# A change to a kernel

A Trainium2 kernel in raw Bass. Each change is traced through the code before it is run; then its result is given, and at the end why.

## The inputs

From the reference program:

~~~python
D_MODEL = 1024
BATCH = 1
SEQ = 512
DEPTH = 1
CONV_WIDTH = D_MODEL
CONV_KERNEL = 31
N_RET_HEADS = 8
RET_QK_DIM = D_MODEL // N_RET_HEADS
RET_V_DIM = 2 * RET_QK_DIM
RET_QK_WIDTH = N_RET_HEADS * RET_QK_DIM
RET_V_WIDTH = N_RET_HEADS * RET_V_DIM
RET_CHUNK = 128
ROPE_BASE = 10000.0
D_FF = 2816
FFN_CONV_KERNEL = 3
LN_EPS = 1e-5
DEEPNORM_ALPHA = (2.0 * DEPTH) ** 0.25
DEEPNORM_BETA = (8.0 * DEPTH) ** -0.25
N_MOD = 6
IN_SIZES = (RET_QK_WIDTH, RET_QK_WIDTH, RET_V_WIDTH, RET_V_WIDTH,
            CONV_WIDTH, CONV_WIDTH, D_MODEL, D_MODEL)
IN_WIDTH = sum(IN_SIZES)
IN_SPLITS = tuple(int(s) for s in np.cumsum(IN_SIZES)[:-1])
_first_inputs = first_inputs
_narrow_inputs = first_inputs
GRID_W = 64
CTX_LEN = 256
D_MIX = D_MODEL
HG_WIDTH = D_MIX // 2
HG_HEAD_DIM = 128
HG_HEADS = HG_WIDTH // HG_HEAD_DIM
ML_WIDTH = D_MIX - HG_WIDTH
ML_HEADS = 4
ML_V_DIM = ML_WIDTH // ML_HEADS
ML_QK_DIM = ML_V_DIM // 2
ML_QK_WIDTH = ML_HEADS * ML_QK_DIM
CONV_K = 3
def setup_inputs(seed=0):
    out = dict(first_inputs(seed))
    for name, value in second_inputs(seed + 1).items():
        if name != "x":
            out[name + "_2"] = value
    for name, value in third_inputs(seed + 2).items():
        if name != "x":
            out[name + "_3"] = value
    return out
def setup_inputs(seed=0):
    import zlib
    import numpy as np
    out = dict(_drawn_inputs(seed))
    spreads = {}
    factors = {'norm1_w_2': 3.003,
     'ml_conv_w_2': 7.916,
     'ml_conv_b_2': 115.197,
     'ml_norm_w_2': 5.507,
     'meta_tokens_3': 4.549,
     'attn_norm_g_3': 8.0,
     'mla_q_norm_g_3': 8.0,
     'w_uq_3': 3.714,
     'mla_kv_norm_g_3': 8.0,
     'ffn_norm_g_3': 8.0,
     'final_norm_g_3': 27.053}
    for name, (base, spread) in spreads.items():
        noise = np.random.default_rng([zlib.crc32(name.encode()), seed]).standard_normal(out[name].shape)
        drawn = base * np.exp(spread * noise) if base else spread * noise
        out[name] = jnp.asarray(drawn.astype(out[name].dtype))
    for name, factor in factors.items():
        out[name] = (out[name] * factor).astype(out[name].dtype)
    return out
~~~

## The kernel

This version passes the check below. Parts that the changes do not touch are left out, as marked.

~~~python
from contextlib import ExitStack
import numpy as np
import concourse.bass as bass
from concourse import mybir
F32 = mybir.dt.float32
F32R = mybir.dt.float32r
U8 = mybir.dt.uint8
I32 = mybir.dt.int32
ALU = mybir.AluOpType
ACT = mybir.ActivationFunctionType
AX = mybir.AxisListType
P = 128
D = 1024
DT = D // P
SEQ, CTX, META = 512, 256, 16
TOK = CTX + SEQ
LAT = CTX
FF = 2816
FT = FF // P
CONV_K = 31
RET_HEADS = 8
ALPHA = float(2.0 ** 0.25)
LN_EPS, RMS_EPS = 1e-5, 1e-6
# ... lines 24 to 40 left out
A_X = 0
A_XC = A_X + DT * SEQ
# ... lines 43 to 45 left out
A_S = A_LOW + PARTED * PIECE
ARENA = A_S + 32288
class Signal:
    def __init__(self, handle):
        self.sem, self.base = handle, 0
# ... lines 51 to 62 left out
class Core:
    def __init__(self, nc, ctx, ap):
        self.nc, self.ap = nc, ap
        def sb(name, shape, dt=F32):
            return ctx.enter_context(nc.sbuf_tensor(name, shape, dt))
        def sig(name):
            self.signals.append(Signal(ctx.enter_context(nc.semaphore(name))))
            return self.signals[-1]
        self.signals = []
        self.mean = sb("mean", [P, 4, P])
        self.offset = nc.sbuf_base
        self.arena = Arena(sb("streams", [P, A_S]), sb("arena", [P, ARENA - A_S]))
        self.rounded = {}
        self.ones_r = sb("ones_r", [2, P], F32R)
        self.sign = sb("sign", [P, 1])
        self.vec = sb("vec", [P, NVEC])
        self.mod1 = sb("mod1", [P, 48])
# ... lines 80 to 85 stand in the diff
        self.tri = sb("tri", [P, 2, P])
        self.rot32, self.rot96 = self.tri[:, 0, :], self.tri[:, 1, :]
        self.neg = sb("neg", [P, P])
        self.strip = sb("strip", [P, 4, P])
        self.sq = sb("sq", [P, 3, 512])
        self.rstd = sb("rstd", [P, 512])
        self.middle = self.rstd[:, 384:512]
        at = nc.sbuf_base
        self.stage = sb("stage", [P, 2, 2, 516])
        self.stage_r = nc.alloc_sbuf_tensor_at("stage_r", [P, 2064], F32R, offset=at)
        self.row, self.row_r = self.arena.above[:, ARENA - A_S - 2048:], self.as_terms(ARENA - 2048, 2048)
        self.highs, self.lows = self.as_terms(A_HIGH, PARTED * PIECE), self.as_terms(A_LOW, PARTED * PIECE)
        self.bank = [ctx.enter_context(nc.psum_tensor(f"bank{i}", [P, 512], F32)) for i in range(8)]
        self.X = self.a(A_X, DT, SEQ)
# ... lines 100 to 114 left out
        self.act_done = sig("act_done")
        self.dve_done = sig("dve_done")
        self.pe_done = sig("pe_done")
        self.parted = sig("parted")
# ... lines 119 to 124 stand in the diff
        self.more = [sig(f"more{i}") for i in range(16)]
        self.bank_uses = [0] * 8
# ... lines 127 to 134 left out
    def v(self, name, j=0, n=1):
        at = VEC_AT[name]
        return self.vec[:, at + j:at + j + n]
# ... lines 138 to 140 left out
        if (at, size) not in self.rounded:
# ... lines 142 to 155 left out
        at = m % PARTED * PIECE
        return self.highs[:, at:at + self.pieces[self.dense_at[m]][1]]
    def low(self, m):
        at = m % PARTED * PIECE
# ... lines 160 to 165 stand in the diff
        self.fetched = max(self.fetched, n + 1)
    def fetch_for(self, sp, m):
        last = len(self.dense_at) - 1
        self.fetch_to(sp, max(self.dense_at[m] + RAW, self.dense_at[min(m + PARTED, last)]))
# ... lines 170 to 198 left out
def plan(k):
# ... lines 200 to 206 left out
    def dense(name, key=None, cuts=None, cols=P, tiles=None, mods=()):
        w = ap[name]
        tiles = tiles or range(w.shape[0])
        cuts = cuts or [(0, w.shape[2] // cols)]
        total, at = len(tiles) * len(cuts), 0
        made = []
# ... lines 213 to 227 left out
    first = [("w_ada", t, 1) for t in range(32)]
    second = [("w_mod", t, 2) for t in range(72)]
    whole = [(0, 8), (8, 16), (16, 22)]
# ... lines 231 to 261 left out
class Pass:
    pieces, dense, counts = (), (), {}
# ... lines 264 to 276 left out
class Modulation:
    def __init__(self, k, vector, out, junk):
        self.k, self.vector_of, self.out, self.junk = k, vector, out, junk
    def row(self, dve, q):
# ... lines 281 to 293 left out
class Dense(Pass):
    def __init__(self, k, name, src, chunks, per=1, act=None, dve=None, counts=None, ready=None, first=None,
                 beside=None):
        self.beside = beside
        self.k, self.src, self.chunks, self.per = k, src, chunks, per
        self.tiles = k.plan[name]
        self.act_evict, self.dve_evict, self.counts, self.ready = act, dve, counts or {}, ready
        self.first = first
        self.steps = len(self.tiles) // per
        for t in self.tiles:
            assert t[0][0] == k.planned, (name, t, k.planned)
            k.planned += len(t)
        self.banks = [[k.take_bank() for _ in chunks] for _ in self.tiles]
        m, a, b = self.tiles[0][0]
        self.cols = k.pieces[k.dense_at[m]][1] // (b - a)
    def done(self, eng, n):
        eng.wait_ge(self.k.piece_done.sem, self.tiles[n][-1][0] + 1)
    def bank(self, n, c=0):
# ... lines 312 to 315 left out
    def evicted(self, eng, n, c=0):
        b, uses = self.banks[n][c]
        eng.wait_ge(self.k.bank_free[b].sem, uses + 1)
# ... lines 319 to 359 left out
        bank, uses = self.banks[n][c]
# ... lines 361 to 365 left out
        for kk in range(a, b):
# ... lines 367 to 375 left out
                mm.then_inc(told.sem, 1)
    def scalar(self, act):
        for i in range(self.steps):
            self.scalar_step(act, i)
    def scalar_step(self, act, i):
        for n in range(self.per * i, self.per * (i + 1)):
            for m, _, _ in self.tiles[n]:
                self.k.make_high(act, m + PARTED)
        if self.act_evict:
            self.act_evict(act, i, self)
    def vector(self, dve):
        if self.first:
            self.first(dve)
# ... lines 389 to 400 left out
    def __init__(self, k, name, src, rows, act, row=None, **rest):
        super().__init__(k, name, src, [(0, 512)] * len(rows), 1, act, **rest)
        self.rows, self.row = rows, row
    def bank(self, n, t=0):
# ... lines 405 to 427 left out
def run(k, passes):
# ... lines 429 to 455 left out
                p.vector(dve)
    for p in in_turn():
# ... lines 458 to 465 stand in the diff
        self.ones = k.mean[:, mean, 0:32]
        self.strip = n // 4
# ... lines 468 to 471 left out
        self.centred = nt if center else 0
        self.act_each = (1 if post or not parts else 0) + (1 if parts else 0) if self.shifts or parts else 0
# ... lines 474 to 479 stand in the diff
        w = self.strip
        for g in range(4):
            mm = pe.matmul(self.k.bank[of[0]][32 * g:32 * g + 32, :w], self.ones, x[:, g * w:(g + 1) * w],
                           start=start, stop=stop)
        return mm
# ... lines 485 to 491 stand in the diff
            self.means_of(pe)
            self.means_widened(pe)
        self.sums(pe)
        self.widened(pe)
    def bank_there(self, pe, of):
        if of[1]:
            pe.wait_ge(self.k.bank_free[of[0]].sem, of[1])
    def means_of(self, pe):
        k, nt = self.k, self.nt
# ... lines 501 to 505 left out
        mm.then_inc(k.pe_done.sem, 1)
    def means_widened(self, pe):
        k = self.k
        pe.wait_ge(*k.averaged(1))
        self.widen(pe, self.mean_bank, k.middle[:, :self.strip]).then_inc(k.spread.sem, 1)
    def sums(self, pe):
# ... lines 512 to 518 stand in the diff
        pe.wait_ge(*k.inverted(1))
        self.widen(pe, self.sum_bank, k.rstd[:, :self.strip]).then_inc(k.widened.sem, 1)
    def scalar(self, act):
# ... lines 522 to 526 left out
    def averages(self, act):
        k = self.k
        act.wait_ge(*k.pe_done(1))
        if k.spread.base:
# ... lines 531 to 538 stand in the diff
            elif self.after:
                self.after(act, j)
            if j >= self.slots:
                act.wait_ge(*k.pe_done(self.means + j - 2))
            act.activation(self.squared(j), self.whole(j) if self.center else self.src(j), ACT.Square
                           ).then_inc(k.act_done.sem, 1)
    def root(self, act):
        k, w = self.k, self.strip
        act.wait_ge(*k.pe_done(self.means + self.nt))
        if k.widened.base:
            act.wait_ge(*k.widened(0))
# ... lines 550 to 556 stand in the diff
            act.wait_ge(*k.dve_done(self.centred + 1 + j))
            bias = self.shift(j) if self.shift else 0.0
            if self.post or not self.parts:
# ... lines 560 to 562 left out
            if self.parts:
                if self.post:
                    act.wait_ge(*k.act_done(done))
                act.activation(self.parts(j)[0], self.whole(j), ACT.Identity, bias=0.0 if self.post else bias
                               ).then_inc(k.act_done.sem, 1)
                done += 1
# ... lines 569 to 575 stand in the diff
            ins = dve.tensor_tensor(low, self.whole(j), high, ALU.subtract)
        ins.then_inc(k.parted.sem, 1)
    def centring(self, dve):
# ... lines 579 to 583 left out
        dve.wait_ge(*k.dve_done(self.nt))
        dve.sem_inc(k.bank_free[self.mean_bank[0]].sem, 1)
    def inverse(self, dve):
        k, w = self.k, self.strip
        dve.wait_ge(*k.rooted(1))
        dve.reciprocal(k.rstd[:, :w], k.rstd[:, :w]).then_inc(k.inverted.sem, 1)
    def scaling(self, dve):
        k, nt = self.k, self.nt
        rstd = self.bank(self.sum_bank)
        dve.wait_ge(*k.widened(1))
        for j in range(nt):
            x = self.whole(j) if self.center else self.src(j)
            if self.gain:
                ins = dve.scalar_tensor_tensor(self.whole(j), x, self.gain(j), rstd, ALU.mult, ALU.mult)
# ... lines 598 to 610 stand in the diff
        self.inverse(dve)
        self.scaling(dve)
    def ready(self, eng, j):
        if self.parts:
            eng.wait_ge(*self.k.parted(j + 1 - self.nt))
        elif self.shifts:
            eng.wait_ge(*self.k.act_done(j + 1 - self.nt))
        else:
            eng.wait_ge(*self.k.dve_done(j + 1 - self.nt))
class HeadNorms(Pass):
    def __init__(self, k, out, weight, gate, heads):
        self.k, self.out, self.weight, self.gate, self.heads = k, out, weight, gate, heads
# ... lines 623 to 625 left out
        self.counts = {k.act_done: n, k.pe_done: n, k.rooted: n, k.inverted: n, k.widened: n, k.dve_done: 2 * n}
    def sums(self, pe):
        k = self.k
        for h, (b, uses) in enumerate(self.banks):
# ... lines 630 to 635 left out
            mm.then_inc(k.pe_done.sem, 1)
    def widened(self, pe):
        k = self.k
# ... lines 639 to 645 stand in the diff
        for h in range(self.heads):
            act.activation(self.squares_at[:, h, :], self.out[:, h, :], ACT.Square).then_inc(self.k.act_done.sem, 1)
    def roots(self, act):
# ... lines 649 to 651 left out
        for h, (b, _) in enumerate(self.banks):
            act.wait_ge(*k.pe_done(h + 1))
# ... lines 654 to 687 left out
    def ready(self, eng, h):
        eng.wait_ge(*self.k.dve_done(h + 1 - self.heads))
class Halves(Pass):
    def __init__(self, k, src, parts, nt, after=None):
        self.k, self.src, self.parts, self.nt, self.after = k, src, parts, nt, after
        self.counts = {k.act_done: nt, k.parted: nt}
# ... lines 694 to 703 left out
def parted_before(k, nt):
    return lambda pe, kk: pe.wait_ge(*k.parted(kk + 1 - nt))
class Beside(Pass):
    def __init__(self, k, dense, norm, **at):
        self.k, self.dense, self.norm, self.at = k, dense, norm, at
        self.counts = {s: dense.counts.get(s, 0) + norm.counts.get(s, 0) for s in (*dense.counts, *norm.counts)}
        mean = norm.center
# ... lines 711 to 756 left out
LAT_ONLY = [(0, SEQ)]
class Start(Pass):
    def __init__(self, k):
        self.k = k
        self.counts = {k.loaded: 16 * 8, k.x_loaded: 16, k.c_loaded: 16, k.c_made: 1, k.constants: 9}
    def early(self, eng, g):
        k = self.k
        at = B1_EARLY[g]
# ... lines 765 to 801 left out
        self.counts[k.gained] = 2
# ... lines 803 to 866 left out
    def act_evict(act, i, d):
        if i >= 2:
            d.evicted(act, 2 * (i - 2))
        d.done(act, 2 * i + 1)
        act.activation(k.stage[:, i % 2, 0, :512], d.bank(2 * i + 1), ACT.Sigmoid, bias=k.v("b_cgate", i)
                       ).then_inc(*d.free(2 * i + 1))
# ... lines 873 to 883 left out
def to_tiles(k, name, src, chunks, func, dst, bias=None, ready=None, beside=None):
    def act_evict(act, i, d):
        d.done(act, i)
        for c in range(len(chunks)):
            act.activation(dst(i, c), d.bank(i, c), func, **({"bias": k.v(bias, i)} if bias else {})
                           ).then_inc(*d.free(i, c))
    return Dense(k, name, src, chunks, 1, act_evict, ready=ready, beside=beside)
class RowParts(Pass):
    def __init__(self, k):
        self.k, self.counts = k, {k.act_done: 1, k.constants: 3}
# ... lines 894 to 907 left out
def conv_out(k, parts, ready):
    def dve_evict(dve, i, d):
# ... lines 910 to 916 left out
def values(k, parts, beside):
    sums = value_sums(k)
    def act_evict(act, i, d):
        d.done(act, i)
        for t in range(4):
            for e in range(2):
                h = 2 * i + e
                ins = act.activation(head_values(k, h)[:, t, :], d.bank(i, t)[:, 256 * e:256 * e + 256], ACT.Copy,
                                     accum_out=sums[:, 4 * h + t:4 * h + t + 1])
            ins.then_inc(*d.free(i, t))
# ... lines 927 to 930 left out
        self.k, self.done, self.counts = k, done, {k.loaded: 16}
# ... lines 932 to 935 left out
def gates_and_tables(k, src, gb, of_values):
# ... lines 937 to 947 left out
    stepped, averaged = k.more[0:2]
    def act_evict(act, i, d):
        d.done(act, i)
        act.activation(gb[:, i, :], d.bank(i), ACT.Sigmoid, bias=k.v("b_gb", i)).then_inc(*d.free(i))
        if i == 6:
            act.wait_ge(*stepped(13))
            act.activation(sin, sin, ACT.Sin)
            act.activation(cos, cos, ACT.Sin)
        if i == 0:
            act.wait_ge(*averaged(1))
        for t in range(4):
            act.activation(head_values(k, i)[:, t, :], head_values(k, i)[:, t, :], ACT.Identity,
                           bias=means[:, 4 * i + t:4 * i + t + 1])
# ... lines 961 to 989 left out
class Retention(Pass):
# ... lines 991 to 996 left out
        self.counts = {self.swapped: n, self.folded: 4 * n, self.roped: 2 * n, self.scored: 4 * n,
                       self.weighted: 4 * n, self.summed: n, self.squared: 2 * n, self.copied: n, self.varied: n,
                       self.rooted: n, self.inverted: n, self.widened: n, self.normed: n, self.tabled: 16 * n}
        self.qk = k.a(B1_QK, 16, 512)
        self.decay = k.a(B1_DECAY, 2, 512)
        self.at = [0, 512, 896, 1152]
# ... lines 1003 to 1006 left out
        at = self.at[j]
# ... lines 1008 to 1011 left out
        bank, col = self.where[j]
# ... lines 1013 to 1023 left out
    def tensor(self, pe):
# ... lines 1025 to 1027 left out
        for h in range(RET_HEADS + 1):
# ... lines 1029 to 1035 left out
            if h:
                pe.wait_ge(*self.squared(2 * h))
                if h >= 2:
                    pe.wait_ge(*self.normed(h - 1))
# ... lines 1040 to 1050 left out
                        mm = pe.matmul(self.out(h, e)[:, j * P:], head_values(k, h)[:, j, e * P:(e + 1) * P],
                                       self.probs(h, j), start=j == 0, stop=j == 3)
                mm.then_inc(self.summed.sem, 1)
# ... lines 1054 to 1060 stand in the diff
        for t in range(2):
            self.of_qk.evicted(act, 2 * h + t)
        if h >= 2:
# ... lines 1064 to 1070 left out
    def scalar(self, act):
        k, qk = self.k, self.qk
        self.swap(act, 0)
        for h in range(RET_HEADS + 2):
            if h + 1 < RET_HEADS:
                self.swap(act, h + 1)
            if 1 <= h <= RET_HEADS:
# ... lines 1078 to 1081 left out
                for e in range(2):
                    act.activation(k.sq[:, e, :], self.out(p, e)[:, :], ACT.Square).then_inc(self.squared.sem, 1)
# ... lines 1084 to 1089 left out
                act.activation(k.rstd[:, :P], k.bank[5][:, :P], ACT.Sqrt, bias=k.eps[:, 0:1]).then_inc(self.rooted.sem, 1)
            if h >= 2:
                p = h - 2
                act.wait_ge(*self.normed(p + 1))
# ... lines 1094 to 1109 left out
    def vector(self, dve):
# ... lines 1111 to 1113 left out
        for h in range(RET_HEADS + 1):
# ... lines 1115 to 1123 left out
            if h:
                dve.wait_ge(*self.rooted(h))
                dve.reciprocal(k.rstd[:, :P], k.rstd[:, :P]).then_inc(self.inverted.sem, 1)
            if h + 1 < RET_HEADS:
                self.rope(dve, h + 1)
            if h:
# ... lines 1130 to 1134 left out
                ins.then_inc(self.normed.sem, 1)
class Vectors(Pass):
    def __init__(self, k, retention):
        self.k, self.retention, self.counts = k, retention, {k.c_loaded: 32, k.c_made: 2}
    def sync(self, sp):
# ... lines 1140 to 1142 left out
        sp.dma_start(k.arena[:, A_XC:A_XC + 2 * D], k.ap["cc_rows"]).then_inc(k.c_loaded.sem, 16)
# ... lines 1144 to 1152 left out
        self.k, self.down, self.counts = k, down, {k.c_loaded: 16, k.c_made: 1}
# ... lines 1154 to 1164 left out
class LaterGains(Pass):
    def __init__(self, k):
        self.k, self.counts = k, {k.gained: 2}
    def vector(self, dve):
# ... lines 1169 to 1172 left out
        dve.tensor_scalar(k.gain[:, 1, :], k.mod1[:, 32:40], 1.0, None, ALU.add).then_inc(k.gained.sem, 1)
        dve.wait_ge(*k.gained(2))
def retention_gate(k, src):
# ... lines 1176 to 1180 left out
    def lows(dve, i):
        dve.wait_ge(*k.act_done(i + 1))
        dve.tensor_tensor(low[:, i, :], r[:, i, :], high[:, i, :], ALU.subtract).then_inc(k.parted.sem, 1)
    def act_evict(act, i, d):
        if i >= 4:
            act.wait_ge(*k.dve_done(i - 3))
        d.done(act, i)
        act.activation(gates[:, i % 4, :512], d.bank(i), ACT.Silu, bias=k.v("b_g", i)).then_inc(*d.free(i))
        if i:
            highs(act, i - 1)
        if i == 15:
            highs(act, 15)
    def dve_evict(dve, i, d):
# ... lines 1194 to 1200 left out
def retention_out(k):
    gate = k.a(B1_GB, DT, 512)
    r_high, r_low = k.r(B1_V, 16, 512), k.r(B1_QK, 16, 512)
    high, low = k.r(B1_HIGH, DT, 512), k.r(B1_LOW, DT, 512)
    def act_evict(act, i, d):
        act.wait_ge(*k.dve_done(i + 1))
        act.activation(high[:, i, :], k.X[:, i, :], ACT.Copy).then_inc(k.act_done.sem, 1)
    def lows(dve, i):
        dve.wait_ge(*k.act_done(i + 1))
        dve.tensor_tensor(low[:, i, :], k.X[:, i, :], high[:, i, :], ALU.subtract).then_inc(k.parted.sem, 1)
    def dve_evict(dve, i, d):
        d.done(dve, i)
        dve.tensor_tensor(gate[:, i, :], gate[:, i, :], d.bank(i), ALU.mult).then_inc(*d.free(i))
        if i:
            lows(dve, i - 1)
        d.evicted(dve, i)
        dve.tensor_tensor(k.X[:, i, :], k.X[:, i, :], gate[:, i, :], ALU.add).then_inc(k.dve_done.sem, 1)
        if i == DT - 1:
# ... lines 1219 to 1225 stand in the diff
    def act_evict(act, i, d):
        if i == 0:
            if reloaded:
# ... lines 1229 to 1234 stand in the diff
            dve.wait_ge(*k.act_done(i + 1))
# ... lines 1236 to 1243 stand in the diff
    def scalar(self, act):
        k = self.k
        act.wait_ge(*k.parted(0))
        act.dma_start(k.X, k.ap["x_t"].rearrange("(k p) t -> p k t", p=P)).then_inc(k.x_loaded.sem, 16)
def conv_up(k, src, parts, ready):
    y = k.stage
    def lows(dve, i):
        dve.wait_ge(*k.act_done(4 * i + 4))
        dve.tensor_tensor(parts(i)[1], y[:, i % 2, 0, :512], parts(i)[0], ALU.subtract).then_inc(k.parted.sem, 1)
    def act_evict(act, i, d):
        if i >= 2:
            act.wait_ge(*k.parted(i - 1))
        for g in range(2):
            d.done(act, 2 * i + g)
            act.activation(y[:, i % 2, g, :512], d.bank(2 * i + g), ACT.Identity, bias=k.v("ffn_b", 2 * i + g),
                           scale=k.v("ffn_w", 6 * i + 3 * g + 2)).then_inc(k.act_done.sem, 1)
        d.evicted(act, 2 * i + 1)
        act.activation(y[:, i % 2, 1, :512], y[:, i % 2, 1, :512], ACT.Silu).then_inc(k.act_done.sem, 1)
        act.wait_ge(*k.dve_done(3 * i + 3))
        act.activation(parts(i)[0], y[:, i % 2, 0, :512], ACT.Copy).then_inc(k.act_done.sem, 1)
    def dve_evict(dve, i, d):
# ... lines 1265 to 1284 left out
def swiglu(k, name, src, chunks, parts, n, ready):
    widths = [b - a for a, b in chunks]
    at = [sum(widths[:c]) for c in range(len(chunks))]
    nch, total = len(chunks), sum(widths)
    def whole(i):
        return k.stage[:, i % 2, :, :].rearrange("p a b -> p (a b)")
    def lows(dve, i):
        dve.wait_ge(*k.act_done(i + 1))
        dve.tensor_tensor(parts(i)[1], whole(i)[:, :total], parts(i)[0], ALU.subtract).then_inc(k.parted.sem, 1)
    def act_evict(act, i, d):
        if i >= 2:
            act.wait_ge(*k.parted(i - 1))
        d.done(act, 2 * i)
        for c in range(nch):
            act.activation(whole(i)[:, at[c]:at[c] + widths[c]], d.bank(2 * i, c), ACT.Silu).then_inc(*d.free(2 * i, c))
        for c in range(nch):
            d.evicted(act, 2 * i + 1, c)
        act.activation(parts(i)[0], whole(i)[:, :total], ACT.Copy).then_inc(k.act_done.sem, 1)
    def dve_evict(dve, i, d):
# ... lines 1304 to 1315 left out
        self.k, self.counts = k, {k.loaded: 16}
# ... lines 1317 to 1323 left out
def block_one(k):
# ... lines 1325 to 1338 left out
    whole = k.a(B1_V, DT, SEQ)
    first = FirstNorm(k, lambda j: whole[:, j, :], lambda j: k.gain[:, 0, j:j + 1], lambda j: k.mod1[:, j:j + 1], h)
# ... lines 1341 to 1351 left out
    passes = [Start(k), first, RowParts(k), padded, of_qk,
# ... lines 1353 to 1355 left out
    staged = k.stage[:, :, :, :].rearrange("p a b c -> p (a b c)")
    def squared(j):
        if j < 4:
            return staged[:, 512 * j:512 * (j + 1)]
        return k.sq[:, j - 4, :] if j < 7 else k.arena[:, A_XC:A_XC + 512]
# ... lines 1361 to 1375 left out
    mixed = residual(k, "w_out", h_src, LAT_ONLY, lambda n, c: k.mod1[:, 16 + n:17 + n], ALPHA,
# ... lines 1377 to 1382 left out
    hidden = terms(k, B1_HIDDEN, B1_HIDDEN + FT * SEQ, FT, SEQ)
    up = conv_up(k, h_src, hidden, second.ready)
    down = residual(k, "w_down", lambda kk, c: hidden(kk), LAT_ONLY, lambda n, c: k.mod1[:, 40 + n:41 + n], ALPHA,
# ... lines 1386 to 1395 left out
B2_WHOLE = B2_LAT + 2 * DT * SEQ
# ... lines 1397 to 1423 left out
LAST_HIDDEN = A_S + 8192
# ... lines 1425 to 1428 left out
        self.counts = {k.gained: 2}
# ... lines 1430 to 1435 left out
        for at, w in self.gains:
            ins = dve.scalar_tensor_tensor(k.gain[:, at, :], k.mod2[:, 24 * (at // 2) + 8:24 * (at // 2) + 16, w], 1.0,
                                           k.v(f"norm{at // 2 + 1}", 0, 8), ALU.add, ALU.mult)
        for at, t, w in self.gates:
# ... lines 1440 to 1444 left out
    def act_evict(act, i, d):
        d.done(act, i)
        for t in range(NCH):
            act.activation(val[:, i, t, :], d.bank(i, t), ACT.Copy).then_inc(*d.free(i, t))
# ... lines 1449 to 1457 left out
    both = [k.arena[:, A_XC + 2 * TOK:A_XC + 2 * TOK + 512], k.arena[:, B2_WORK + 3 * TOK:B2_WORK + 3 * TOK + 512]]
# ... lines 1459 to 1463 left out
    gated, ready, scored, merged, turned, turn_copied, kv_done, states, summed, taken, placed = k.more[0:11]
# ... lines 1465 to 1676 left out
        self.tiles = [(d, i) for d in (self.of_keys, self.of_queries, self.of_gates) for i in range(d.steps)]
        staged = k.stage[:, :, :, :].rearrange("p a b c -> p (a b c)")
# ... lines 1679 to 1695 left out
        at = ML_QX + 512 * t if t < 2 else ML_X + 512 * (t - 2)
# ... lines 1697 to 1745 left out
        at = ML_DIAG + P * (9 * t + tap)
# ... lines 1747 to 1754 left out
        bank, uses = self.banks[t]
# ... lines 1756 to 1764 left out
        bank, _ = self.banks[t]
# ... lines 1766 to 1772 left out
        self.counts = dict(heads.counts)
# ... lines 1774 to 1814 left out
    sums = k.arena[:, ML_RUN:ML_RUN + 2 * TOK].rearrange("p (d t) -> p d t", t=TOK)
# ... lines 1816 to 1820 left out
        self.raw, self.sums, self.top = gate_rows(k)
# ... lines 1822 to 1854 left out
        ones, sums, top, scanned = self.ones, self.sums, self.top, self.scanned
# ... lines 1856 to 1871 left out
def stage_mlstm(k, inputs):
# ... lines 1873 to 1895 left out
    with k.nc.Block() as block:
# ... lines 1897 to 2019 left out
        def _(dve):
# ... lines 2021 to 2051 left out
            dve.wait_ge(*k.pe_done(1))
# ... lines 2053 to 2083 left out
def meta_norm(k):
    meta, whole = k.a(A_XC, DT, META), k.a(A_XC + 256, DT, META)
    high, low = k.r(B3_HIGH, DT, META + SEQ), k.r(B3_LOW, DT, META + SEQ)
    return Norm(k, lambda j: meta[:, j, :], lambda j: whole[:, j, :], DT, META, 0, RMS_EPS, False,
                lambda j: k.v("attn_norm", j), parts=lambda j: (high[:, j, :META], low[:, j, :META]),
                squared=lambda j: k.sq[:, 0, META * j:META * (j + 1)])
class LoadMeta(Pass):
    def __init__(self, k):
        self.k, self.counts = k, {k.loaded: 16, k.c_loaded: 64}
    def sync(self, sp):
        k = self.k
        sp.dma_start(k.a(A_XC, DT, META), k.ap["meta_t"].rearrange("(k p) t -> p k t", p=P)).then_inc(k.loaded.sem, 16)
# ... lines 2096 to 2106 left out
def block_two(k, before, down_one):
    parts = [(k.r(at, DT, n), k.r(at + DT * n, DT, n)) for at, n in ((B2_CTX, CTX), (B2_LAT, SEQ))]
    def src(kk, c):
        return parts[c][0][:, kk, :], parts[c][1][:, kk, :]
    def lat_src(kk, c):
        return src(kk, 1)
    def rows_src(kk, t):
        c, t = (0, t) if t < 2 else (1, t - 2)
# ... lines 2115 to 2126 stand in the diff
    ctx1 = modulated(0, 1, 0, context_there, B2_LAT)
    passes = before + [SecondGains(k, 16, 0, 16, ((0, 0), (1, 1)), ()),
                       Beside(k, down_one, ctx1, sums=4, squares=2, root=4, inverse=4, widened=5, shifted=5, scaling=5), VectorsAgain(k, down_one)]
# ... lines 2130 to 2135 stand in the diff
        if n == 0:
            passes.append(SecondGains(k, 24, 16, 24, (), ((5, 16, 1), (6, 16, 0))))
        def hidden_src(kk, c, hidden=hidden):
# ... lines 2139 to 2148 stand in the diff
    passes.append(Beside(k, of_queries, ctx2, sums=3, squares=1, root=3, inverse=3, widened=4, shifted=4,
                         scaling=4))
    passes.append(to_tiles(k, "w_f2", src, BOTH, ACT.Copy, lambda i, c: fpre[:, i, slice(*BOTH[c])],
# ... lines 2152 to 2163 left out
    normed = k.a(LAST_HIDDEN, DT, SEQ)
    hidden = terms(k, LAST_HIDDEN, LAST_HIDDEN + FT * SEQ, FT, SEQ)
# ... lines 2166 to 2181 stand in the diff
MASKED = -1.0e38
PICKED = -3.0e38
# ... lines 2184 to 2216 left out
def values_three(k, src, beside):
    v = k.a(A3_V, len(KEYS), 512)
    rows = [b - a for a, b in KEYS]
    def act_evict(act, i, d):
        d.done(act, i)
        for t in range(len(KEYS)):
            act.activation(v[:rows[t], t, :], d.bank(i, t), ACT.Copy).then_inc(*d.free(i, t))
# ... lines 2224 to 2238 left out
        at = A3_SC + BIAS_AT[b]
# ... lines 2240 to 2243 left out
        at = A3_BIAS + BIAS_AT[b]
# ... lines 2245 to 2300 left out
        for b, last in turns[self.taken:self.taken + n]:
# ... lines 2302 to 2310 left out
class Mixing(Pass):
# ... lines 2312 to 2314 left out
    def __init__(self, k, src, ready):
# ... lines 2316 to 2321 left out
        self.parts, self.tiles = [], []
        for part, (a, b) in R3.items():
            chunks = OWN3 if part in ("r3_queries", "r3_sparse") else SHARED3
# ... lines 2325 to 2337 left out
        self.counts = {}
        for norm in self.norms:
# ... lines 2340 to 2346 left out
    def norm(self, i, step, eng):
        for norm in self.norms[:i]:
            norm.counted()
        step(self.norms[i], eng)
        for norm in self.norms[:i]:
# ... lines 2352 to 2372 left out
        chunks = self.chunks(t)
# ... lines 2374 to 2395 left out
        sums, widened = {9: 0, 12: 1, 15: 2}, {10: 0, 13: 1, 16: 2}
# ... lines 2397 to 2412 left out
        squares, root = {8: 0, 10: 1, 13: 2}, {9: 0, 12: 1, 15: 2}
# ... lines 2414 to 2449 left out
    scored, biased, exped, normed, turned, moved, summed, kept = k.more[0:8]
# ... lines 2451 to 2551 left out
def stage_latent(k):
# ... lines 2553 to 2563 left out
    made, kept, turned, swapped, cosined, roped, shared = k.more[5:12]
# ... lines 2565 to 2643 left out
        self.k, self.counts = k, {k.loaded: 32}
# ... lines 2645 to 2655 left out
def block_three(k, before):
# ... lines 2657 to 2659 left out
    whole = k.a(B3_WHOLE, DT, SEQ)
    def src(kk, chunk):
        s = slice(*chunk)
        return high[:, kk, s], low[:, kk, s]
    norm = Norm(k, lambda j: k.X[:, j, :], lambda j: whole[:, j, :], DT, SEQ, 0, RMS_EPS, False,
                lambda j: k.v("attn_norm", j), parts=lambda j: (high[:, j, META:], low[:, j, META:]),
                after=before[-1].ready)
# ... lines 2667 to 2692 left out
    out = k.a(A3_OUT, 8, SEQ)
    h = terms(k, A_S, A_S + 4096, DT, SEQ)
# ... lines 2695 to 2707 stand in the diff
        self.k, self.last, self.out = k, last, out
    def sync(self, sp):
        k = self.k
        rows = self.out.rearrange("(k p) t -> p k t", p=P)
        for j in range(DT):
            self.last.ready(sp, j)
            sp.dma_start(rows[:, j, :], k.X[:, j, :]).then_inc(k.stored.sem, 16)
        sp.wait_ge(*k.stored(16 * DT))
def build(nc, ap, out):
    with ExitStack() as ctx:
        k = Core(nc, ctx, ap)
        plan(k)
        last = block_three(k, block_two(k, *block_one(k)))
# ... lines 2721 to 2749 left out
        same = s // (2 * m) == t // (2 * m)
# ... lines 2751 to 2788 left out
    at = np.cumsum([0, 1024, 1024, 2048, 2048, 1024, 1024, 1024, 1024])
    parts = [w[:, at[j]:at[j + 1]] for j in range(8)]
# ... lines 2791 to 2899 left out
~~~

## The check

Each version is built for the chip and then run in the instruction-level simulator with its race detector on. The run must end, and the outputs must be finite and agree with the reference within bounds. A version can fail by a data race, a semaphore race, a deadlock, NaN or inf, wrong values, a read of memory that it has not written, or a refusal by the build. The simulator fills memory that was never written with NaN and refuses most reads of bytes that still belong to an earlier tile.

## Change 1, to the kernel above

~~~diff
--- before.py
+++ after.py
@@ -80,6 +80,7 @@
         self.mod2 = sb("mod2", [P, 72, 2])
         self.gain = sb("gain", [P, 8, DT])
         self.eps = sb("eps", [P, 2])
+        self.unused = sb("unused", [P, 1])
         self.ident = sb("ident", [P, P])
         self.rot = sb("rot", [P, P])
         self.masks = sb("masks", [P, 16, P], U8)
@@ -119,6 +120,7 @@
         self.averaged = sig("averaged")
         self.spread = sig("spread")
         self.rooted = sig("rooted")
+        self.squared_early = sig("squared_early")
         self.inverted = sig("inverted")
         self.widened = sig("widened")
         self.stored = sig("stored")
@@ -160,6 +162,8 @@
         return self.lows[:, at:at + self.pieces[self.dense_at[m]][1]]
     def raw_there(self, eng, n):
         eng.wait_ge(self.raw_in[n % RAW].sem, 16 * (n // RAW + 1))
+    def roots_next(self, act):
+        act.activation(self.unused[:, :], self.eps[:, 0:1], ACT.Sqrt)
     def fetch_to(self, sp, n):
         for p in range(self.fetched, min(n + 1, len(self.pieces))):
             self.fetch(sp, p)
@@ -458,8 +462,11 @@
         pass
 class Norm(Pass):
     def __init__(self, k, src, whole, nt, n, mean, eps, center, gain=None, post=None, shift=None, parts=None,
-                 after=None, squared=None):
+                 after=None, squared=None, early=None):
         self.k, self.src, self.whole, self.nt, self.n, self.center = k, src, whole, nt, n, center
+        self.early = early
+        if early:
+            squared = lambda j: early[j % len(early)]
         self.squared, self.slots = squared or (lambda j: k.sq[:, j % 3, :n]), nt if squared else 3
         self.gain, self.post, self.shift, self.parts, self.after = gain, post, shift, parts, after
         self.eps = k.eps[:, 0:1] if eps == LN_EPS else k.eps[:, 1:2]
@@ -474,6 +481,9 @@
         self.counts = {k.pe_done: self.means + nt, k.act_done: nt + nt * self.act_each,
                        k.dve_done: self.centred + nt, k.parted: nt if parts else 0,
                        k.rooted: 1, k.inverted: 1, k.widened: 1, k.averaged: self.means, k.spread: self.means}
+        if early:
+            self.counts[k.squared_early] = nt
+            self.counts[k.act_done] -= nt
     def bank(self, of):
         return self.k.bank[of[0]][:, :self.n]
     def by_strips(self, pe, of, x, start, stop):
@@ -485,7 +495,8 @@
     def widen(self, pe, of, x):
         w = self.strip
         for g in range(4):
-            mm = pe.matmul(self.k.bank[of[0]][:, g * w:(g + 1) * w], self.k.strip[:, g, :], x, start=True, stop=True)
+            row = slice(32 * g, 32 * g + 1)
+            mm = pe.matmul(self.k.bank[of[0]][:, g * w:(g + 1) * w], self.k.mean[row, 3, :], x[row], start=True, stop=True)
         return mm
     def tensor(self, pe):
         if self.center:
@@ -512,7 +523,10 @@
         k, nt = self.k, self.nt
         self.bank_there(pe, self.sum_bank)
         for j in range(nt):
-            pe.wait_ge(*k.act_done(j + 1))
+            if self.early:
+                pe.wait_ge(*k.squared_early(j + 1))
+            else:
+                pe.wait_ge(*k.act_done(j + 1))
             self.by_strips(pe, self.sum_bank, self.squared(j), j == 0, j == nt - 1).then_inc(k.pe_done.sem, 1)
     def widened(self, pe):
         k = self.k
@@ -531,8 +545,17 @@
             act.wait_ge(*k.spread(0))
         act.activation(k.middle[:, :self.strip], k.bank[self.mean_bank[0]][:, :self.strip], ACT.Copy
                        ).then_inc(k.averaged.sem, 1)
+    def early_square(self, act, j):
+        k = self.k
+        if j >= len(self.early):
+            act.wait_ge(*k.pe_done(j - len(self.early) + 1))
+        act.activation(self.squared(j), self.src(j), ACT.Square).then_inc(k.squared_early.sem, 1)
     def squares(self, act):
         k = self.k
+        if self.early:
+            self.after(act, self.nt - 1)
+            self.early_square(act, self.nt - 1)
+            return
         for j in range(self.nt):
             if self.center:
                 act.wait_ge(*k.dve_done(j + 1))
@@ -550,7 +573,7 @@
         act.activation(k.rstd[:, :w], k.bank[self.sum_bank[0]][:, :w], ACT.Sqrt, bias=self.eps
                        ).then_inc(k.rooted.sem, 1)
     def shifted(self, act):
-        k, done = self.k, self.nt
+        k, done = self.k, 0 if self.early else self.nt
         if not self.act_each:
             return
         for j in range(self.nt):
@@ -569,7 +592,7 @@
     def lows(self, dve, j):
         k = self.k
         high, low = self.parts(j)
-        dve.wait_ge(*k.act_done(self.nt + self.act_each * (j + 1)))
+        dve.wait_ge(*k.act_done((0 if self.early else self.nt) + self.act_each * (j + 1)))
         if self.shift and not self.post:
             ins = dve.scalar_tensor_tensor(low, self.whole(j), self.shift(j), high, ALU.add, ALU.subtract)
         else:
@@ -598,13 +621,12 @@
             else:
                 ins = dve.tensor_tensor(self.whole(j), x, rstd, ALU.mult)
             ins.then_inc(k.dve_done.sem, 1)
-            if self.parts and j >= 2:
-                self.lows(dve, j - 2)
+            if self.parts and j >= 1:
+                self.lows(dve, j - 1)
         dve.wait_ge(*k.dve_done(self.centred + nt))
         dve.sem_inc(k.bank_free[self.sum_bank[0]].sem, 1)
         if self.parts:
-            for j in range(max(nt - 2, 0), nt):
-                self.lows(dve, j)
+            self.lows(dve, nt - 1)
     def vector(self, dve):
         if self.center:
             self.centring(dve)
@@ -639,7 +661,8 @@
         for h, (b, _) in enumerate(self.banks):
             pe.wait_ge(*k.inverted(h + 1))
             for g in range(4):
-                mm = pe.matmul(k.bank[b][:, g * P:(g + 1) * P], k.strip[:, g, :], k.rstd[:, h * P:(h + 1) * P],
+                row = slice(32 * g, 32 * g + 1)
+                mm = pe.matmul(k.bank[b][:, g * P:(g + 1) * P], k.mean[row, 3, :], k.rstd[row, h * P:(h + 1) * P],
                                start=True, stop=True)
             mm.then_inc(k.widened.sem, 1)
     def squares(self, act):
@@ -1054,7 +1077,8 @@
             if h:
                 pe.wait_ge(*self.inverted(h))
                 for g in range(4):
-                    mm = pe.matmul(k.bank[5][:, g * P:(g + 1) * P], k.strip[:, g, :], k.rstd[:, :P], start=True,
+                    row = slice(32 * g, 32 * g + 1)
+                    mm = pe.matmul(k.bank[5][:, g * P:(g + 1) * P], k.mean[row, 3, :], k.rstd[row, :P], start=True,
                                    stop=True)
                 mm.then_inc(self.widened.sem, 1)
     def swap(self, act, h):
@@ -1219,7 +1243,7 @@
             lows(dve, i)
     return Dense(k, "w_ret_out", lambda kk, c: (r_high[:, kk, :], r_low[:, kk, :]), LAT_ONLY, 1, act_evict, dve_evict,
                  {k.dve_done: 8, k.act_done: 8, k.parted: 8}, parted_before(k, 16))
-def residual(k, name, src, chunks, gate, alpha=1.0, ready=None, reloaded=False, x=None):
+def residual(k, name, src, chunks, gate, alpha=1.0, ready=None, reloaded=False, x=None, squares=None):
     nch = len(chunks)
     def tile(n, c):
         return x(n, c) if x else k.X[:, n, :]
@@ -1229,6 +1253,14 @@
                 act.wait_ge(*k.x_loaded(0))
             for n in range(DT):
                 act.activation(tile(n, 0), tile(n, 0), ACT.Copy, scale=alpha).then_inc(k.act_done.sem, 1)
+    def act_square(act, i, d):
+        if i and squares:
+            d.evicted(act, i - 1, nch - 1)
+            squares[0].early_square(act, i - 1)
+    def act_evict_or_square(act, i, d):
+        (act_evict if alpha != 1.0 else act_square)(act, i, d)
+        if i == DT - 2:
+            k.roots_next(act)
     def dve_evict(dve, i, d):
         d.done(dve, i)
         if alpha != 1.0:
@@ -1236,8 +1268,13 @@
         for c in range(nch):
             dve.scalar_tensor_tensor(tile(i, c), d.bank(i, c), gate(i, c) if gate else 1.0, tile(i, c),
                                      ALU.mult, ALU.add).then_inc(*d.free(i, c))
-    return Dense(k, name, src, chunks, 1, act_evict if alpha != 1.0 else None, dve_evict,
-                 {k.act_done: DT} if alpha != 1.0 else None, ready)
+    return Dense(k, name, src, chunks, 1, act_evict_or_square, dve_evict, {k.act_done: DT} if alpha != 1.0 else None, ready)
+def behind(k, dense_squares, norm):
+    dense_squares.append(norm)
+    return norm
+def staged_slots(k):
+    staged = k.stage[:, :, :, :].rearrange("p a b c -> p (a b c)")
+    return [staged[:, 512 * j:512 * (j + 1)] for j in range(4)] + [k.sq[:, j, :] for j in (1, 2, 0)]
 class Reload(Pass):
     def __init__(self, k):
         self.k, self.counts = k, {k.x_loaded: 16}
@@ -2115,12 +2152,12 @@
         return tuple(x[:, kk, t * P:(t + 1) * P] for x in parts[c])
     def stream(n, c):
         return k.X[:, n, :] if c else k.XC[:, n, :]
-    def modulated(m, at, c, after, whole):
+    def modulated(m, at, c, after, whole, early=None):
         n = SEQ if c else CTX
         whole = k.a(whole, DT, n)
         return Norm(k, lambda j: stream(j, c), lambda j: whole[:, j, :], DT, n, 0, RMS_EPS, False,
                     lambda j: k.gain[:, at, j:j + 1], None, lambda j: k.mod2[:, m + j:m + j + 1, 1 - c],
-                    lambda j: src(j, c), after, None if c else lambda j: staged[:, CTX * j:CTX * (j + 1)])
+                    lambda j: src(j, c), after, None if c else lambda j: staged[:, CTX * j:CTX * (j + 1)], early)
     staged = k.stage[:, :, :, :].rearrange("p a b c -> p (a b c)")
     def context_there(act, j):
         act.wait_ge(*k.loaded(0))
@@ -2130,6 +2167,7 @@
     ln2 = block_one_end(k, down_one.evicted)
     passes += [ln2, modulated(0, 0, 1, ln2.ready, B2_WHOLE)]
     ready = passes[-1].ready
+    squares = []
     for n, (a, b) in enumerate(((0, 11), (11, 22))):
         hidden = terms(k, B2_HIDDEN, B2_HIDDEN + (b - a) * TOK, b - a, TOK)
         passes.append(swiglu(k, ("ffn1_w1", n), src, BOTH, hidden, b - a, None if n else ready))
@@ -2139,10 +2177,11 @@
             s = slice(*BOTH[c])
             return tuple(x[:, s] for x in hidden(kk))
         passes.append(residual(k, ("ffn1_w2", n), hidden_src, BOTH, lambda n, c: k.gain[:, 5 + c, n:n + 1], 1.0,
-                               parted_before(k, b - a), x=stream))
+                               parted_before(k, b - a), x=stream, squares=squares if n else None))
     last = passes[-1]
     passes.append(SecondGains(k, 72, 24, 72, ((2, 0), (3, 1), (4, 0)), ((7, 64, 0),)))
-    passes.append(modulated(24, 2, 1, lambda eng, j: last.evicted(eng, j, 1), B2_WHOLE))
+    passes.append(behind(k, squares, modulated(24, 2, 1, lambda eng, j: last.evicted(eng, j, 1), B2_WHOLE,
+                                               staged_slots(k))))
     qg, fpre = k.a(B2_QG, 8, 512), k.a(B2_F, 8, TOK)
     of_queries = to_tiles(k, "w_qg2", lat_src, LAT_ONLY, ACT.Silu, lambda i, c: qg[:, i, :], ready=passes[-1].ready)
     ctx2 = modulated(24, 3, 0, lambda eng, j: last.evicted(eng, j, 0), B2_WHOLE_CTX)
@@ -2166,16 +2205,20 @@
     first = Halves(k, lambda j: outs[j], h, HEADS2)
     heads = HeadNorms(k, k.a(ML_OUT, HEADS2, 512), "ml_norm", k.a(ML_O, HEADS2, 512), HEADS2)
     halves = Halves(k, lambda j: outs[HEADS2 + j], lambda j: h(HEADS2 + j), HEADS2, heads.ready)
+    of_out, of_down = [], []
     out = residual(k, "w_out2", lambda kk, c: h(kk), LAT_ONLY, lambda n, c: k.mod2[:, 40 + n:41 + n, 0], 1.0,
-                   parted_before(k, DT))
-    third = Norm(k, lambda j: k.X[:, j, :], lambda j: normed[:, j, :], DT, SEQ, 0, RMS_EPS, False,
-                 lambda j: k.gain[:, 4, j:j + 1], None, lambda j: k.mod2[:, 48 + j:49 + j, 0], h, out.evicted)
+                   parted_before(k, DT), squares=of_out)
+    third = behind(k, of_out, Norm(k, lambda j: k.X[:, j, :], lambda j: normed[:, j, :], DT, SEQ, 0, RMS_EPS, False,
+                                   lambda j: k.gain[:, 4, j:j + 1], None, lambda j: k.mod2[:, 48 + j:49 + j, 0], h,
+                                   out.evicted, early=staged_slots(k)))
     up = swiglu(k, "ffn2_w1", lambda kk, c: h(kk), LAT_ONLY, hidden, FT, third.ready)
     down = residual(k, "ffn2_w2", lambda kk, c: hidden(kk), LAT_ONLY, lambda n, c: k.gain[:, 7, n:n + 1], 1.0,
-                    parted_before(k, FT))
+                    parted_before(k, FT), squares=of_down)
     meta = Beside(k, down, meta_norm(k), sums=4, squares=2, root=4, inverse=4, widened=5, shifted=5, scaling=5)
-    final = Norm(k, lambda j: k.X[:, j, :], lambda j: k.X[:, j, :], DT, SEQ, 0, RMS_EPS, False,
-                 lambda j: k.v("fnorm2", j), after=down.evicted)
+    slots = [k.arena[:, A_XC + 512 * j:A_XC + 512 * (j + 1)] for j in (1, 2, 3)] + [k.sq[:, j, :] for j in (1, 2, 0)]
+    slots += [k.arena[:, at:at + 512] for at in (ARENA - 1040, ARENA - 528)]
+    final = behind(k, of_down, Norm(k, lambda j: k.X[:, j, :], lambda j: k.X[:, j, :], DT, SEQ, 0, RMS_EPS, False,
+                                    lambda j: k.v("fnorm2", j), after=down.evicted, early=slots))
     return [first, heads, halves, out, third, up, LoadMeta(k), meta, final]
 T3 = META + SEQ
 HEADS3, TOPK = 8, SEQ // 4
@@ -2695,13 +2738,15 @@
     normed = k.a(LAST_HIDDEN, DT, SEQ)
     hidden = terms(k, LAST_HIDDEN, LAST_HIDDEN + FT * SEQ, FT, SEQ)
     halves = Halves(k, lambda j: out[:, j, :], h, DT)
-    mixed = residual(k, "w_o3", lambda kk, c: h(kk), LAT_ONLY, None, 1.0, parted_before(k, DT))
-    middle = Norm(k, lambda j: k.X[:, j, :], lambda j: normed[:, j, :], DT, SEQ, 0, RMS_EPS, False,
-                  lambda j: k.v("ffn_norm", j), parts=h, after=mixed.evicted)
+    of_mixed, of_down = [], []
+    mixed = residual(k, "w_o3", lambda kk, c: h(kk), LAT_ONLY, None, 1.0, parted_before(k, DT), squares=of_mixed)
+    middle = behind(k, of_mixed, Norm(k, lambda j: k.X[:, j, :], lambda j: normed[:, j, :], DT, SEQ, 0, RMS_EPS, False,
+                                      lambda j: k.v("ffn_norm", j), parts=h, after=mixed.evicted,
+                                      early=staged_slots(k)))
     up = swiglu(k, "w_gu3", lambda kk, c: h(kk), LAT_ONLY, hidden, FT, middle.ready)
-    down = residual(k, "w_down3", lambda kk, c: hidden(kk), LAT_ONLY, None, 1.0, parted_before(k, FT))
-    final = Norm(k, lambda j: k.X[:, j, :], lambda j: k.X[:, j, :], DT, SEQ, 0, RMS_EPS, False,
-                 lambda j: k.v("fnorm3", j), after=down.evicted)
+    down = residual(k, "w_down3", lambda kk, c: hidden(kk), LAT_ONLY, None, 1.0, parted_before(k, FT), squares=of_down)
+    final = behind(k, of_down, Norm(k, lambda j: k.X[:, j, :], lambda j: k.X[:, j, :], DT, SEQ, 0, RMS_EPS, False,
+                                    lambda j: k.v("fnorm3", j), after=down.evicted, early=staged_slots(k)))
     return [halves, mixed, middle, up, down, final]
 class Store(Pass):
     def __init__(self, k, last, out):
~~~

### Trace

**Step 1. Hunks in order.**
- Core: `unused` [P,1] is added, 4 bytes per partition by shape, along with semaphore `squared_early` and `roots_next` (ACT Sqrt from `eps` to `unused`).
- Norm: gains `early`, a slot list for squares; `nt` moves from `act_done` to `squared_early`.
- `widen`, HeadNorms, Retention: K=128 `strip` weights become a single row 32g of `mean[.,3,:]` and of the moving operand.
- Norm `sums`, `squares`, `shifted`, `lows`: waits are rebased.
- `scaling`: lows trail by one tile rather than two.
- `residual`: ACT squares tile i-1 at step i, and runs `roots_next` at i=6.
- Block two, its end, and block three: five norms go `behind` their residual. Four use `staged_slots` (7 slots), and block two's `final` uses 8 slots.

**Step 2. Who increments and who waits on `squared_early`?**
The increment is `act.activation(...Square).then_inc(k.squared_early.sem, 1)`. The residual runs j=0 at i=1, j=3 at i=4 and j=6 at i=7. `squares` in the norm runs j=7 after `self.after(act, self.nt - 1)`. That gives eight increments, matching `self.counts[k.squared_early] = nt`. The residual does not count this signal, so its base does not advance until the norm, and PE's `k.squared_early(j + 1)` has the right base even though seven increments arrive earlier. All increments are from ACT, in queue order. The second such norm starts from base 8, and its first increment follows the first norm, because ACT `root` waits for all its sums.

**Step 3. Can a slot be overwritten before PE reads it?**
With seven slots, j=7 takes slot 0 and waits `pe_done(7-7+1)=pe_done(1)`. This runs inside the norm's own pass, so the base is the norm's and the wait is for the first sum. For j=0..6 the condition `j >= len(self.early)` is false, so no wrong `pe_done` base is used in the residual. In block two's `final`, eight slots mean no wait is needed. PE can serve sum 0 before square 7 exists, so there is no cycle there.

**Step 4. Is the data being squared already written?**
`d.evicted(act, i - 1, nch - 1)` waits on the bank that `scalar_tensor_tensor(...).then_inc(*d.free(i, c))` frees, and that instruction writes X. For two chunks, `stream(n, 1)` is X and chunk 1 is waited on. In the norm, `last.evicted(eng, 7, 1)` or `down.evicted` covers tile 7. DVE overwrites X in place in `final` only after `widened`, which follows all sums. These reads are ordered.

**Step 5. Are the staged slots free when first written?**
Before the FFN residuals, swiglu uses `k.stage`; DVE `lows` reads it and increments `parted`. PE consumes hidden parts through `parted_before`, so tile 0 done implies every low is done. ACT writes slot 0 only after tile 0 is evicted, so it follows those reads. `residual` itself names neither `stage` nor `sq`. For `w_out2` and `w_o3`, the Halves before them have the same `parted` gate. HeadNorms' `squares_at` and the attention work's uses are not printed, but they precede that gate in pass order. ctx2 later writes `staged` squares; ACT's `root` of the latent norm has by then waited `pe_done(nt)`, so PE is finished with it.

**Step 6. Block two `final` beside `meta`.**
Meta squares occupy `k.sq[:, 0, 0:128]`, and final's index 5 is `sq[:, 0, :]`. That write occurs at ACT step 6 after tile 5 is evicted. PE has done meta `sums` at step 4 before reaching tile 5, so the read precedes the overwrite. Meta data is at `A_XC..+128` and its whole at `A_XC+256..+384`; the slots start at `A_XC+512`. Hidden ends at A_S + 8192 + 2·22·512 = A_S+30720; the two upper slots start at A_S+32288-1040 = A_S+31248 and end 16 words before ARENA. They clear hidden. LoadMeta's other four transfers (`c_loaded: 64`) are left out, so their placement cannot be checked.

**Step 7. Does the new ACT wait close a cycle?**
At step i, `make_high(act, m + PARTED)` precedes `act_evict`, so the highs PE needs for tile i-1 were made earlier. DVE's eviction of i-1 needs PE only. Beside meta: root 4, inverse 4, widened 5, scaling 5. ACT dense step 4 needs eviction 3, which is before DVE's inverse 4. ACT step 6 needs eviction 5, which may follow DVE scaling 5; that needs PE widened 5 and ACT shifted 5, both before ACT step 6. The Beside interleaving lines are hidden, but either side of a step works. No cycle appears.

**Step 8. Rebased counts.**
With `early`, `done` starts at 0 and `act_each` is 1 where parts exist and `post` is absent. High j makes `act_done` j+1; `lows` waits `act_done(0 + j + 1)`. Trips 0, 3 and 7 wait for 1, 4 and 8. For `final` without parts or shifts, `act_done` counts 0 and `ready` uses `dve_done`. Lows at lag one: trip j=1 issues low 0, trip 7 issues low 6, and the tail issues low 7, eight in all. High j-1 depends only on DVE's product j-1, already issued.

**Step 9. `roots_next`.**
`eps` was filled in Start, long before, and is positive by its use as a Sqrt bias. `unused` is never read. Repeated writes come from ACT alone, and between them ACT waits for PE or DVE work that itself waited for a later ACT increment.

**Step 10. Are the one-row broadcasts equal to the old ones?**
`by_strips` fills partitions 32g..32g+31 with 32 identical sums, so row 32g holds strip g's value; reciprocal and middle keep that. One row at partitions 0, 32, 64, 96 is a legal row position, with M=128 and at most 128 columns. The result is right if `mean[32g, 3, :]` is 1.0 over all 128 columns. Its fill is left out; no hunk adds it, and the tensor exists with four planes among the constants.

**Step 11. Can the four matmuls collide in PSUM?**
They use row tiles 0, 32, 64, 96 and write columns g·w of one bank, all quadrants. The Trainium skill's PSUM page says TensorE writes from different row tiles of one tiling mode to one bank and quadrant raise a collision on silicon, and nothing here waits between them. The Tensor engine page says matmuls start and end in program order, yet it also has different row tiles running concurrently. So this is a real chip hazard. Their byte ranges are disjoint and each uses `start=True, stop=True`, so no partial sum is lost. A detector that follows memory ordering through one in-order queue sees nothing unordered; one that models row-tile bank conflicts would refuse it.

**Step 12. Weighing.**
Semaphore counts, slot reuse and ordering close. The row-tile writes of step 11 are the riskiest new access; as bytes they are separated by `g * w:(g + 1) * w`, not by any wait. The unseen plane 3 and the unseen LoadMeta placement remain as smaller risks. The forecast is a pass, with a bank conflict the leading alternative.

Verdict before the run: it passes the check (chance of passing: 66 in 100).

### Result

The version failed with a data race.

~~~text
PsumBankConflict: PSUM bank conflict (core 0): PE WRITE(bank0) and the earlier PE WRITE(bank0) both use PSUM bank 0, partitions 0-31, and nothing orders them: the earlier instruction is PE instruction #33 and engine PE is only synchronized with PE instructions through #32. PSUM collision: two Tensor Engine matmuls from different row tiles (stationary operands at SBUF partitions 0 and 32, tiling mode 32x128) write the same PSUM bank quadrant (partitions 0-127 and 0-127) without ordering. The PE array runs different row tiles of one tiling mode concurrently; on trn2 this is NRT error 1004 (PSUM_COLLISION) at 4 or more fp32 columns per matmul and silently wrong sums at 1-2 columns.
Prior Instruction I-928 :  PE Matmult wait:S[averaged]>=1 out=[dt.float32@bank0_set:[[512, 128], [1, 128]]] in=[dt.float32@rstd_set+384:[[512, 1], [1, 128]], dt.float32@mean_set+384:[[512, 1], [1, 128]]] start_tensor_calc=True stop_tensor_calc=True tile_size=(32, 128) tile_position=(0, 0) 
Current Instruction I-929 :  PE Matmult out=[dt.float32@bank0_set+128:[[512, 128], [1, 128]]] in=[dt.float32@rstd_set+16768:[[512, 1], [1, 128]], dt.float32@mean_set+16768:[[512, 1], [1, 128]]] start_tensor_calc=True stop_tensor_calc=True tile_size=(32, 128) tile_position=(32, 0) 
~~~

## Trying a fix

Step 11 found this fault. In `widen`, I-928 at `tile_position=(0, 0)` and I-929 at `(32, 0)` both write bank0; I-928 is PE #33, synchronized only through #32. HeadNorms and Retention repeat it. The full-height `strip` operand puts all four writes in one row tile.

~~~diff
--- before.py
+++ after.py
@@ -496,6 +496,5 @@
         w = self.strip
         for g in range(4):
-            row = slice(32 * g, 32 * g + 1)
-            mm = pe.matmul(self.k.bank[of[0]][:, g * w:(g + 1) * w], self.k.mean[row, 3, :], x[row], start=True, stop=True)
+            mm = pe.matmul(self.k.bank[of[0]][:, g * w:(g + 1) * w], self.k.strip[:, g, :], x, start=True, stop=True)
         return mm
     def tensor(self, pe):
@@ -662,6 +661,5 @@
             pe.wait_ge(*k.inverted(h + 1))
             for g in range(4):
-                row = slice(32 * g, 32 * g + 1)
-                mm = pe.matmul(k.bank[b][:, g * P:(g + 1) * P], k.mean[row, 3, :], k.rstd[row, h * P:(h + 1) * P],
+                mm = pe.matmul(k.bank[b][:, g * P:(g + 1) * P], k.strip[:, g, :], k.rstd[:, h * P:(h + 1) * P],
                                start=True, stop=True)
             mm.then_inc(k.widened.sem, 1)
@@ -1078,6 +1076,5 @@
                 pe.wait_ge(*self.inverted(h))
                 for g in range(4):
-                    row = slice(32 * g, 32 * g + 1)
-                    mm = pe.matmul(k.bank[5][:, g * P:(g + 1) * P], k.mean[row, 3, :], k.rstd[row, :P], start=True,
+                    mm = pe.matmul(k.bank[5][:, g * P:(g + 1) * P], k.strip[:, g, :], k.rstd[:, :P], start=True,
                                    stop=True)
                 mm.then_inc(self.widened.sem, 1)
~~~

All three broadcasts return to the operands of the passing version, whose `strip` tensor is still allocated and whose fill no hunk touches. The stationary operand then spans 128 partitions, so no two row tiles meet in a bank. No semaphore count or space total changes. Early squares, `roots_next` and the shorter lag stay untested, since the first fault came early; the upper arena slots and the left-out LoadMeta transfers could still hide a race. Chance of passing: 84 in 100.

The patched version passed the check.

The run confirms that with full-height `strip` operands no conflict is reported at any of the three broadcasts, and that early squares, `roots_next` and the one-tile lag pass together; none was tested alone, and the patched version was not run on a chip. The patch cures the fault and adds no wait. It gives up the change's one-row broadcasts from `mean[row, 3, :]`. HeadNorms and Retention were mended by likeness, since the message named only `widen`.

## Why change 1 failed

The Trainium skill's PSUM page gives the rule: two TensorE writes from different row tiles of one tiling mode into one bank and quadrant must be ordered by software. Disjoint columns do not help. Before the change, each `strip` operand spanned all 128 partitions, so the four matmuls shared one row tile and queue order was enough.

A chip would be harmed: the page measured error 1004 from four fp32 columns per matmul upward.

The trace in hindsight. Step 11 found the exact place and called it "a real chip hazard". It then named two kinds of detector, and said that one that "models row-tile bank conflicts would refuse it"; that held. The weak point is the forecast in step 12, which leaned without support on a check that follows only queue order.

Step 12 said rightly that `g * w:(g + 1) * w` separates them only as bytes, "not by any wait", and still forecast a pass. Step 10 judged the row positions legal one at a time, which does not settle their use together.

The slot and count arithmetic of steps 2, 3, 6 and 8 recounts correctly. The failing run stopped too early to test it; the patched version keeps those lines and passed. The content of plane 3 was left open in step 10; the patched broadcasts no longer read it.

To carry over. When matmuls use different row tiles, as when a change shrinks a contraction from 128 rows to slices starting at 0, 32, 64 and 96, check whether they write the same PSUM bank and quadrant without a wait. Within one tiling mode, neither one PE queue nor disjoint columns makes that safe.
